# A change to a kernel

A Trainium2 kernel in Tile. Each change is traced through the code before it is run; then its result is given, and at the end why.

## The inputs

From the reference program:

~~~python
D_MODEL = 1024
BATCH = 1
SEQ = 512
DEPTH = 1
GDN_HEADS = 8
GDN_DK = 128
GDN_DV = 128
GDN_CONV = 4
GDN_CHUNK = 64
FOX_HEADS = 8
FOX_DH = 128
FOX_BLOCK = 128
D_FF = 4 * D_MODEL
EPS = 1e-6
GDN_QK_W = GDN_HEADS * GDN_DK
GDN_V_W = GDN_HEADS * GDN_DV
FOX_W = FOX_HEADS * FOX_DH
IN_SPLITS = (GDN_QK_W, GDN_QK_W, GDN_V_W, GDN_V_W, GDN_HEADS, GDN_HEADS,
             FOX_W, FOX_W, FOX_W, FOX_HEADS, D_MODEL, D_MODEL)
N_IN = sum(IN_SPLITS)
kernel_name = "hybrid_gdn_fox_gated_merge_block"
_drawn_inputs = setup_inputs
def setup_inputs(seed: int = 0) -> dict:
    key = jax.random.key(seed)
    ks = jax.random.split(key, 20)
    f32 = jnp.float32
    def nrm(k, shape, fan_in):
        return jax.random.normal(k, shape, f32) * (fan_in ** -0.5)
    def gain(k, shape):
        return 1.0 + 0.02 * jax.random.normal(k, shape, f32)
    dt = jnp.exp(jax.random.uniform(ks[5], (DEPTH, GDN_HEADS), f32,
                                    minval=float(np.log(1e-3)), maxval=float(np.log(1e-1))))
    return {
        "x": jax.random.normal(ks[0], (BATCH, SEQ, D_MODEL), f32),
        "norm_mix_g": gain(ks[1], (DEPTH, D_MODEL)),
        "w_in": nrm(ks[2], (DEPTH, D_MODEL, N_IN), D_MODEL),
        "gdn_conv_w": nrm(ks[3], (DEPTH, GDN_CONV, 2 * GDN_QK_W + GDN_V_W), GDN_CONV),
        "gdn_a_log": jnp.log(jax.random.uniform(ks[4], (DEPTH, GDN_HEADS), f32, minval=1.0, maxval=16.0)),
        "gdn_dt_bias": dt + jnp.log(-jnp.expm1(-dt)),
        "gdn_norm_g": gain(ks[6], (DEPTH, GDN_DV)),
        "fox_q_norm_g": gain(ks[7], (DEPTH, FOX_DH)),
        "fox_k_norm_g": gain(ks[8], (DEPTH, FOX_DH)),
        "fox_f_bias": jax.random.uniform(ks[9], (DEPTH, FOX_HEADS), f32, minval=2.0, maxval=6.0),
        "w_proj_gdn": nrm(ks[10], (DEPTH, GDN_V_W, D_MODEL), GDN_V_W),
        "w_proj_fox": nrm(ks[11], (DEPTH, FOX_W, D_MODEL), FOX_W),
        "w_out": nrm(ks[12], (DEPTH, D_MODEL, D_MODEL), D_MODEL),
        "norm_mlp_g": gain(ks[13], (DEPTH, D_MODEL)),
        "w_up": nrm(ks[14], (DEPTH, D_MODEL, D_FF), D_MODEL),
        "w_down": nrm(ks[15], (DEPTH, D_FF, D_MODEL), D_FF),
    }
def setup_inputs(seed=0):
    import zlib
    import numpy as np
    out = dict(_drawn_inputs(seed))
    spreads = {}
    factors = {'norm_mix_g': 4.378,
     'gdn_norm_g': 8.0,
     'fox_q_norm_g': 8.0,
     'fox_k_norm_g': 8.0,
     'norm_mlp_g': 12.158}
    for name, (base, spread) in spreads.items():
        noise = np.random.default_rng([zlib.crc32(name.encode()), seed]).standard_normal(out[name].shape)
        drawn = base * np.exp(spread * noise) if base else spread * noise
        out[name] = __import__('jax').numpy.asarray(drawn.astype(out[name].dtype))
    for name, factor in factors.items():
        out[name] = (out[name] * factor).astype(out[name].dtype)
    return out
~~~

## The kernel

This version passes the check below. Parts that the changes do not touch are left out, as marked.

~~~python
from contextlib import ExitStack
import concourse.bass as bass
import concourse.tile as tile
from concourse import mybir
from concourse.masks import (make_causal_mask, make_identity,
                             make_lower_triangular, make_upper_triangular)
F32 = mybir.dt.float32
F32R = mybir.dt.float32r
AF = mybir.ActivationFunctionType
ALU = mybir.AluOpType
AX = mybir.AxisListType
PSUM = bass.MemoryType.PSUM
DRAM = bass.MemoryType.DRAM
P = 128
T = 512
D = 1024
KT = D // P
H = 8
NCH = T // P
EPS = 1e-6
NPG = 53
NACC = 12
NB21 = 2
LA_MLP = 3
LA_RAW_MLP = 5
PER_UNIT = 2
PIN = (400, 400, 0)
NMM = 3
NZX = 5
DC = 2
IN_AT = 6
LATE = 2
NFW = 2
NWARM = 10
NZ1 = 5
LA_NEW = 7
LA_RAW = 3
LA_SPLIT = 2
INV_STEP = (2500, 900)
def hybrid_block(tc, a, out):
    nc = tc.nc
    ctx = ExitStack()
    cp = ctx.enter_context(tc.tile_pool(name="cp", bufs=1))
    pgp = ctx.enter_context(tc.tile_pool(name="pgp", bufs=NPG))
    wraw = ctx.enter_context(tc.tile_pool(name="wraw", bufs=3))
    whl = ctx.enter_context(tc.tile_pool(name="whl", bufs=4))
    smp = ctx.enter_context(tc.tile_pool(name="smp", bufs=8))
    drp = ctx.enter_context(tc.tile_pool(name="drp", bufs=1, space=DRAM))
    mix = ExitStack()
    cm = mix.enter_context(tc.tile_pool(name="cm", bufs=1))
    rwp = mix.enter_context(tc.tile_pool(name="rwp", bufs=3))
    atp = mix.enter_context(tc.tile_pool(name="atp", bufs=1))
    sbp = mix.enter_context(tc.tile_pool(name="sbp", bufs=1))
    fxp = mix.enter_context(tc.tile_pool(name="fxp", bufs=2))
    swp = mix.enter_context(tc.tile_pool(name="swp", bufs=2))
    psx = ExitStack()
    pmm = psx.enter_context(tc.tile_pool(name="pmm", bufs=NMM, space=PSUM))
    pat = psx.enter_context(tc.tile_pool(name="pat", bufs=8 - NMM, space=PSUM))
    n_names = [0]
    def nm(s):
        n_names[0] += 1
        return f"{s}_{n_names[0]}"
    TAGS = {"junk": 2, "proj": 4}
    TAGS_OF = {"relu": "proj", "z": "proj", "sg": "proj", "sq": "junk"}
    FOX_TAGS = ("bias", "p", "pTs")
    def page(dt=F32, s="pg"):
        if s in FOX_TAGS:
            return fxp.tile([P, T], dt, tag=s, name=nm(s))
        tag = TAGS_OF.get(s, s)
        if tag in TAGS:
            return pgp.tile([P, T], dt, tag=tag, name=nm(s), bufs=TAGS[tag])
        return pgp.tile([P, T], dt, tag="pg", name=nm(s))
    KEEP = ("ones", "ident", "c_norm_mlp_g", "ss_h", "r2_h")
    def const(shape, s, dt=F32):
        return (cp if s in KEEP else cm).tile(shape, dt, tag=s, name=s)
    def small(n, s="sm"):
        return smp.tile([P, n], F32, tag="sm", name=nm(s))
    mmfree = [f"mm{i}" for i in range(NMM)]
    def mmps(s="mm", keep=False):
        tag = mmfree.pop(0)
        t = pmm.tile([P, T], F32, tag=tag, name=nm(s), bufs=1)
        if keep:
            return t, tag
        mmfree.append(tag)
        return t
    def atps(s="at"):
        return pat.tile([P, T], F32, tag="at", name=nm(s))
    def v3(ap, n):
        return ap.rearrange("p (a b) -> p a b", a=n)
    def bc(ap, n):
        return ap.unsqueeze(2).to_broadcast(list(ap.shape) + [n])
    def cs(c):
        return slice(c * P, (c + 1) * P)
    mm = nc.tensor.matmul
    vec, act, pool = nc.vector, nc.scalar, nc.gpsimd
    def transposes(src, s):
        pt = atps(s)
        for c in range(NCH):
            nc.tensor.transpose(pt[:, cs(c)], src[:, cs(c)], ident)
        return pt
    tasks = []
    def tick():
        for t in list(tasks):
            try:
                next(t)
            except StopIteration:
                tasks.remove(t)
    def finish(*which):
        while any(t in tasks for t in which):
            tick()
    def start(gen):
        tasks.append(gen)
        return gen
    stores = []
    def store_late(dst, src):
        for _ in range(LATE):
            yield
        nc.sync.dma_start(dst, src)
    seq = [("w_ab", 0)] + [("w_z", i) for i in range(NZ1)]
    seq += [("w_gdn", i) for i in range(12)] + [("w_fox", i) for i in range(12)]
    seq += [("w_z", i) for i in range(NZ1, H)] + [("w_gdn", 12 + i) for i in range(12)]
    NST = 7
    STREAM = [("P1", 0), ("P2", 0), ("P5", 0), ("P1", 1), ("P3", 0), ("P6", 0), ("P2", 1), ("P7", 0), ("P5", 1),
              ("P4", 0), ("P3", 1), ("P6", 1)]
    STREAM += [e for c in range(2, NST)
               for e in (("P1", c), ("P2", c), ("P7", c - 1), ("P5", c), ("P4", c - 1), ("P3", c), ("P6", c))]
    STREAM += [(None, 0), ("P7", NST - 1), (None, 1), ("P4", NST - 1)]
    seq += [(p, ("w_st", c, 0)) if p else ("w_pg", c) for p, c in STREAM]
    seq += [("w_pg", i) for i in range(2, KT)] + [("w_pf", i) for i in range(KT)]
    NC, NSUB = 4, 2
    ORDER = ("P1", "P2", "P5", "P3", "P6", "P7", "P4")
    MLP = [("w_o", 0, p, s_) for p, s_ in (("P1", 0), ("P2", 0), ("P1", 1), ("P2", 1))]
    MLP += [(w, 0, p, s_) for w, ps in (("w_o", ORDER[2:]), ("w_u", ORDER[:2])) for p in ps for s_ in range(NSUB)]
    for c in range(NC):
        more = c + 1 < NC
        MLP += [(w, c_, p, s_) for w, c_, p in (
            ("w_u", c, "P5"), ("w_d", c - 1 if more else -1, "P4"), ("w_u", c, "P3"), ("w_u", c, "P6"), ("w_u", c, "P7"),
            ("w_u", c, "P4"), ("w_d", c, "P1"), ("w_d", -1 if more else c - 1, "P4"), ("w_d", c, "P2"), ("w_d", c, "P5"),
            ("w_u", c + 1, "P1"), ("w_d", c, "P3" if more else "P6"), ("w_d", c, "P6" if more else "P3"),
            ("w_u", c + 1, "P2"), ("w_d", c, "P7")) for s_ in range(NSUB) if 0 <= c_ < NC]
    MLP += [("w_d", NC - 1, "P4", s_) for s_ in range(NSUB)]
    FACTOR = {"P1": (0, None), "P2": (3, None), "P5": (1, "P1"), "P6": (2, "P5"), "P3": (2, None), "P7": (1, "P3"),
              "P4": (3, "P6")}
    seq += [(p, (w, c, s_)) for w, c, p, s_ in MLP]
    raws, units = {}, []
    pos = [0]
    factors = {}
    fresh = []
    def load(n):
        nme, i = seq[n]
        if nme in FACTOR:
            w, c, s_ = i
            q, old = FACTOR[nme]
            if old is None:
                if w == "w_st":
                    raw = (swp if nme == "P1" else wraw).tile([P, D], F32, tag="raw", name=nm("sraw"))
                else:
                    raw = fresh[2 if nme == "P2" else s_].tile([P, D], F32, tag="raw", name=nm("draw"))
                nc.sync.dma_start(raw, a[w][c, q, s_])
            else:
                raw = factors[old, i]
                assert seq.index((old, i)) < len(units)
                nc.gpsimd.dma_start(raw, a[w][c, q, s_], accum_op=ALU.add)
            factors[nme, i] = raw
            raws[n] = raw, [slice(0, D)]
            return
        w = 256 if nme == "w_ab" else D
        raw = wraw.tile([P, D], F32, tag="raw", name=nm("raw"))
        cuts = [slice(0, 512), slice(512, D)] if 0 < n < 3 else [slice(0, w)]
# ... lines 170 to 172 left out
    def prefetch_raw(n):
        for m in range(pos[0], min(len(seq), n)):
            if m not in raws:
                load(m)
    def prefetch_new(n):
        for m in range(pos[0], min(len(seq), n)):
            if fresh and m not in raws and seq[m][0] in FACTOR and FACTOR[seq[m][0]][1] is None and seq[m][1][0] != "w_st":
                load(m)
    def prefetch_split(n):
        while len(units) < min(len(seq), n):
            raw, cuts = raws[len(units)]
            hi = whl.tile([P, D], F32R, tag="hi", name=nm("hi"))
            if not units:
# ... lines 186 to 188 left out
                vec.tensor_tensor(h3[:, :, 32:64], r3, h3[:, :, 0:32].bitcast(F32), op=ALU.subtract)
                units.append((hi, None))
                continue
            lo = whl.tile([P, D], F32R, tag="lo", name=nm("lo"))
            for c in cuts:
                act.copy(hi[:, c], raw[:, c])
                vec.tensor_tensor(lo[:, c], raw[:, c], hi[:, c].bitcast(F32), op=ALU.subtract)
            units.append((hi, lo))
    def unit(nme):
        n = pos[0]
        assert seq[n][0] == nme, (seq[n], nme)
        pos[0] += 1
        prefetch_split(n + 1 + LA_SPLIT)
        prefetch_raw(n + 1 + LA_RAW)
        prefetch_new(n + 1 + LA_NEW)
        return units[n]
    def dense(nme, rhi, rlo, cols=P):
        hi, lo = unit(nme)
        ps = mmps()
        o = ps[:cols, :]
        for k in range(KT):
            w = hi[:, k * cols:(k + 1) * cols]
            mm(o, w, rhi(k), start=(k == 0), stop=False)
            mm(o, w, rlo(k), start=False, stop=False)
        tick()
        for k in range(KT):
            mm(o, lo[:, k * cols:(k + 1) * cols], rhi(k), start=False, stop=(k == KT - 1))
        return ps
    def split(src, scale=None, dst=None):
        hi, lo = dst or (page(F32R, "hi")[:, :], page(F32R, "lo")[:, :])
        if scale is None:
            act.copy(hi, src)
            vec.tensor_tensor(lo, src, hi.bitcast(F32), op=ALU.subtract)
        else:
            act.activation(hi, src, AF.Copy, scale=scale)
            vec.scalar_tensor_tensor(lo, src, scale, hi.bitcast(F32),
                                     op0=ALU.mult, op1=ALU.subtract)
        return hi, lo
# ... lines 227 to 233 left out
    make_identity(nc, ident)
    pw = atps("warm")
    for _ in range(NWARM):
        mm(pw[:, 0:P], ones, ones, start=True, stop=True)
    def small_in(name, shape, eng=None):
        t = const(shape, "c_" + name)
        (eng or nc.sync).dma_start(t, a[name])
        return t
    def small_row(name, n):
        t = const([P, n], "c_" + name)
        nc.sync.dma_start(t, a[name].partition_broadcast(P))
        return t
# ... lines 246 to 273 left out
    def rsq(dst, src):
        pool.tensor_tensor(dst, src, expo[:, 0:src.shape[-1]], op=ALU.pow)
    def sumsq(sqs):
        pss = atps("ss")
        for c in range(NCH):
            mm(pss[:, c * 64:(c + 1) * 64], sqs[:, cs(c)], ones[:, 0:64], start=True, stop=True)
        return pss
    def inv_rms(pss, rs, rb):
        for c in range(NCH):
            vec.tensor_scalar(rs[:, c:c + 1], pss[:, c * 64:c * 64 + 1], 1.0 / D, EPS, op0=ALU.mult, op1=ALU.add)
        rsq(rs, rs)
        yield
        prb = atps("rb")
        for c in range(NCH):
            mm(prb[:, cs(c)], rs[:, c:c + 1].to_broadcast([P, P]), ident, start=True, stop=True)
        act.copy(rb, prb)
# ... lines 290 to 292 left out
    def xh(k):
        return xs[k][0]
    def xl(k):
        return xs[k][1]
    def uh(k):
        return uhi[k][:, :]
    def ul(k):
        return ulo[k][:, :]
# ... lines 301 to 303 left out
    for pool_, tag, n in early:
        t = pool_.tile([P, n * T], F32R, tag=tag, name=nm("xs"))
        spots += [t[:, i * T:(i + 1) * T] for i in range(n)]
    sqs = page(s="proj")
    for k in range(KT):
        xs.append(split(xt[k], mix_g[:, k:k + 1], dst=spots[2 * k:2 * k + 2] if k < 3 else None))
        if k < 2:
            prefetch_split(2 + k)
        sq = page(s="sq") if k else sqs
        act.activation(sq, xt[k], AF.Square)
        if k:
            vec.tensor_tensor(sqs, sqs, sq, op=ALU.add)
    first = [unit("w_ab"), unit("w_z"), unit("w_z")]
    fps = [mmps() for _ in first]
    for k in range(KT):
        w = first[0][0][:, k * 64:(k + 1) * 64]
        mm(fps[0][:64, :], w, xh(k), start=(k == 0), stop=False)
        mm(fps[0][:64, :], w, xl(k), start=False, stop=(k == KT - 1))
        for (hi, lo), o in zip(first[1:], fps[1:]):
            mm(o, hi[:, cs(k)], xh(k), start=(k == 0), stop=False)
            mm(o, hi[:, cs(k)], xl(k), start=False, stop=False)
            mm(o, lo[:, cs(k)], xh(k), start=False, stop=(k == KT - 1))
    pss = sumsq(sqs)
    def normalise():
        for k in range(KT):
            pool.tensor_tensor(xt[k], xt[k], rb, op=ALU.mult)
            split(xt[k], mix_g[:, k:k + 1], dst=(uh(k), ul(k)))
            nc.sync.dma_start(ud[k], xt[k])
            if k % 2:
                yield
    ud = drp.tile([KT, P, T], F32, tag="ud", name="ud")
    uforms = {}
    for k in range(4):
        for p, kb, i in (("P1", k, 0), ("P2", k + 4, 0), ("P4", k + 4, 1)):
            uforms[p, k] = uh(kb)[:, i * 256:(i + 1) * 256], ul(kb)[:, i * 256:(i + 1) * 256]
    def factors_u():
        lo, hi = slice(0, 256), slice(256, 512)
        for part in range(2):
# ... lines 342 to 349 left out
            s1, s2 = page(s="ux"), page(s="ux")
            for p in ("P5", "P7", "P6", "P3"):
                yield
                x = s1 if p == "P5" else s2
                for f in range(2):
                    k = 2 * part + f
                    o = slice(f * 256, f * 256 + 256)
                    in0, in1, op = {"P7": (c[k][:, lo], c[k][:, hi], ALU.subtract),
                                    "P5": (c[k][:, hi], c[k + 4][:, hi], ALU.subtract),
                                    "P6": (s1[:, o], c[k][:, lo], ALU.subtract),
                                    "P3": (c[k + 4][:, lo], s2[:, o], ALU.add)}[p]
                    vec.tensor_tensor(x[:, o], in0, in1, op=op)
                xh_, xl_ = split(x)
# ... lines 363 to 373 left out
    rowd = drp.tile([3, NCH, H, P], F32, tag="rowd", name="rowd")
    def rowc(t):
        return t[:, :].unsqueeze(1).to_broadcast([P, NCH, H])
    def gates(ps):
# ... lines 378 to 381 left out
        yield
        pt = atps("abt")
        for c in range(NCH):
            mm(pt[:, c * 32:(c + 1) * 32], abT[:64, cs(c)], blk_id[0:64, :], start=True, stop=True)
        ab = const([P, NCH, 32], "ab")
        vec.tensor_tensor(ab, v3(pt[:, 0:NCH * 32], NCH), bc(rs[:, :], 32), op=ALU.mult)
        act.activation(beta, ab[:, :, 8:16], AF.Exp, scale=-1.0)
        aexp = const([P, H], "aexp")
# ... lines 390 to 416 left out
        yield
        pc = atps("cum")
        mm(pc[:, 0:64], upper, gf[:, :, :].rearrange("p a b -> p (a b)"), start=True, stop=True)
        mm(pc[:, 64:128], ones, gf[:, :, :].rearrange("p a b -> p (a b)"), start=True, stop=True)
# ... lines 421 to 434 left out
        yield
        pt = atps("rowsT")
        nc.tensor.transpose(pt[:96, 0:P], rows[:, :, :, :].rearrange("p k c h -> p (k c h)"), ident)
        rowsT = const([96, P], "rowsT")
        vec.tensor_copy(rowsT, pt[:96, 0:P])
        nc.sync.dma_start(rowd[:, :, :, :].rearrange("k c h t -> (k c h) t"), rowsT)
        vec.tensor_tensor(kds, tot[:, :, 0:8], cum[:, :, 0:8], op=ALU.subtract)
# ... lines 442 to 444 left out
    def row_tile(src, v=None):
        t = rwp.tile([P, T], F32, tag="row", name=nm("row"))
        nc.sync.dma_start(v3(t[:, :], NCH) if v else t, src)
        return t
    def row_page(kind, h):
        return row_tile(rowd[kind, :, h, :].partition_broadcast(P), True)
    G = 4
    NI = G * NCH
    B = 32
    ssqa = const([P, NCH, H], "ssqa")
    oad = drp.tile([H, P, T], F32, tag="oad", name="oad")
    zd = drp.tile([H, P, T], F32, tag="zd", name="zd")
    inverted = [False, False]
    obd = drp.tile([H, P, T], F32, tag="obd", name="obd")
    def uppers(shape=(P, NCH, P)):
        return upper[:, :].unsqueeze(1).to_broadcast(list(shape))
    def decays(g, box, after=None):
        while after is not None and after in tasks:
            yield
        hs = range(g * G, g * G + G)
        brs = {}
        for p in range(0, G, DC):
            pds = {}
            for h in hs[p:p + DC]:
                pds[h] = atps("D")
                for j, gg in enumerate((ghi[:, :, :].bitcast(F32), glo)):
                    gu = page(F32R, "gu")
# ... lines 472 to 483 left out
        for h in hs:
            br = row_page(1, h)
            eb = page(s="eb")
            pool.tensor_tensor(eb, box[h][0], br, op=ALU.mult)
            box[h].append(eb)
            yield
    def project(h, j):
        ps = dense("w_gdn", uh, ul)
        cw = convw[:, h * 3 + j, :]
        y = page(s="conv")
        act.activation(y, ps, AF.Copy, scale=cw[:, 3:4])
        for i in (2, 1, 0):
            s = 3 - i
            vec.scalar_tensor_tensor(y[:, s:], ps[:, :T - s], cw[:, i:i + 1], y[:, s:],
                                     op0=ALU.mult, op1=ALU.add)
        act.activation(y, y, AF.Silu)
        return y
    def squares(src, sums):
        junk = page(s="junk")
        for c in range(NCH):
            act.activation(junk[:, cs(c)], src[:, cs(c)], AF.Square, accum_out=sums[:, c:c + 1])
    def head(h, AT, q, k, v, box, res):
# ... lines 506 to 517 left out
        yield
        pq = transposes(q, "qtm")
        squares(pq, ssqa[:, :, h])
        yield
        pv = transposes(v, "vtm")
# ... lines 523 to 528 left out
        hi_ = h % G
        pkk = atps("kk")
        for c in range(NCH):
            mm(pkk[:, cs(c)], k[:, cs(c)], k[:, cs(c)], start=True, stop=True)
# ... lines 533 to 536 left out
        yield
        pkq = atps("kq")
        for c in range(NCH):
            mm(pkq[:, cs(c)], k[:, cs(c)], q[:, cs(c)], start=True, stop=True)
# ... lines 541 to 547 left out
    HB = B // 2
    x_id = const([P, B * HB], "x_id")
    def invert(AT, rest, ahead):
# ... lines 551 to 555 left out
        E_ = sbp.tile([P, B * B], F32, tag="sub", name=nm("E"))
        vec.transpose(E_[:, :].rearrange("p (c d i) -> p c d i", c=B, d=2),
                      dg[:, :].rearrange("p (i c) -> p c i", i=NI).unsqueeze(2).to_broadcast([P, B, 2, NI]))
        X_ = page(s="X")
# ... lines 560 to 564 left out
        for j in range(B - 1):
            r, n = B - 1 - j, j // 2 + 1
            tmp = smp.tile([P, 144], F32, tag="tmp", name=nm("tmp"), bufs=2)
# ... lines 568 to 578 left out
        XT = page(s="XT")
# ... lines 580 to 582 left out
        X2 = sbp.tile([P, NI, 64], F32, tag="sub", name=nm("X2"))
# ... lines 584 to 603 left out
        pq = atps("Tq")
# ... lines 605 to 609 left out
        for j0 in range(0, NI, 8):
            pq = atps("Q6")
            for i in range(8):
                mm(pq[64:128, i * 64:(i + 1) * 64], AT[0:64, j0 + i, 64:128], X2[0:64, j0 + i, :],
                   start=True, stop=True)
            q6 = page(s="Q6s")
            vec.tensor_copy(q6[64:128, :], pq[64:128, :])
            yield
            pq = atps("T6")
            for i in range(8):
                mm(pq[0:64, i * 64:(i + 1) * 64], q6[64:128, i * 64:(i + 1) * 64], AT[64:128, j0 + i, 64:128],
                   start=True, stop=True)
            act.mul(AT[0:64, j0:j0 + 8, 64:128], v3(pq[0:64, :], 8), -1.0)
        yield
    vec.transpose(x_id[:, :].rearrange("p (r c) -> p c r", c=HB),
                  blk_id[:, :].unsqueeze(2).to_broadcast([P, B, NI]))
    def fetch(g, hd, kind, c):
        t = page(s="hd")
        nc.sync.dma_start(v3(t[:, :], G), hd[kind, c])
        return [t[:, cs(i)] for i in range(G)]
    outs = []
    def gdn_out(g, c, om, junk):
# ... lines 632 to 643 left out
        yield
        pt = transposes(om, "omT")
        vec.scalar_tensor_tensor(z, pt, gdn_g, z, op0=ALU.mult, op1=ALU.mult)
        for _ in range(LATE):
            yield
        nc.sync.dma_start(oad[hs, :, s].rearrange("h p e -> p h e"), v3(z[:, :], G))
    def scan(g, AT, hd, got):
        st = None
        vs, kns, ams = got
        for c in range(NCH):
            s = cs(c)
            if c > 0:
                pw = atps("w")
                for i in range(G):
                    mm(pw[:, cs(i)], ks[i], st[:, cs(i)], start=True, stop=True)
# ... lines 659 to 662 left out
                yield
            pv = atps("v")
            for i in range(G):
                mm(pv[:, cs(i)], AT[:, i * NCH + c, :], vs[i], start=True, stop=True)
# ... lines 667 to 671 left out
            if c < NCH - 1:
                pS = atps("S")
                for i in range(G):
                    mm(pS[:, cs(i)], kns[i], vn[:, cs(i)], start=True, stop=True)
# ... lines 676 to 678 left out
                else:
                    for i in range(G):
                        vec.scalar_tensor_tensor(sn[:, cs(i)], st[:, cs(i)], dec[:, c, g * G + i:g * G + i + 1],
                                                 pS[:, cs(i)], op0=ALU.mult, op1=ALU.add)
            po = atps("o")
            for i in range(G):
                if c > 0:
# ... lines 686 to 691 left out
            if c < NCH - 1:
# ... lines 693 to 695 left out
                qs, ams = fetch(g, hd, 1, c + 1), fetch(g, hd, 4, c + 1)
            outs.append(start(gdn_out(g, c, om, junk)))
            yield
    def group_chain(g, AT, hd, heads):
        while any(t in tasks for t in heads):
            yield
        got = []
        yield from invert(AT, INV_STEP[g], lambda: got.extend(fetch(g, hd, kind, 0) for kind in (3, 2, 4)))
        inverted[g] = True
        yield from scan(g, AT, hd, got)
    def gdn_group(g, box):
        AT = atp.tile([P, NI, P], F32, tag="AT", name=nm("AT"))
        hd = drp.tile([5, NCH, P, G, P], F32, tag=f"hd{g}", name=f"hd{g}")
        hts = []
        for i in range(G):
            h = g * G + i
            ys = []
            for j in range(3):
                ys.append(project(h, j))
                tick()
            hts.append(start(head(h, AT, *ys, box, hd)))
        return start(group_chain(g, AT, hd, hts))
    fq = []
    hold = [False]
    taken = [0]
    at = [0]
    rows_of = {}
    def bias_rows(n):
        if n < len(fq) and n not in rows_of:
            rows_of[n] = row_page(2, fq[n][0])
        return rows_of.get(n)
    def fox_worker(after=None):
        while after is not None and not inverted[after]:
            yield
        while taken[0] < H:
# ... lines 731 to 748 left out
            bias_rows(taken[0])
            ptq = atps("fqT")
            ptk = atps("fkT")
            for tb in range(NCH):
                t = qk[tb // 2]
# ... lines 754 to 765 left out
            for step in range(NCH + 2):
                i = step
                if i < NCH:
# ... lines 769 to 773 left out
                    vec.scalar_tensor_tensor(bias[:, s], nr[:, s], cc[:, i, h:h + 1], caus,
                                             op0=ALU.add, op1=ALU.add)
                    psc = atps("sc")
                    mm(psc[:, :n], qT[:, s], kT[:, :n], start=True, stop=True)
                    sm = small(4, "fsm")
                    pt = page(s="p")
                    vec.tensor_tensor_reduce(out=pt[:, :n], in0=psc[:, :n], in1=bias[:, :n], scale=1.0,
                                             scalar=-3.0e38, op0=ALU.add, op1=ALU.max, accum_out=sm[:, 0:1])
                    vec.tensor_scalar(sm[:, 1:2], sm[:, 0:1], -1.0, None, op0=ALU.mult)
                    act.activation(pt[:, :n], pt[:, :n], AF.Exp, bias=sm[:, 1:2], accum_out=sm[:, 2:3])
                    st[i] = [pt, sm]
                i = step - 1
                if 0 <= i < NCH:
                    n = (i + 1) * P
                    pt, sm = st[i]
                    vec.reciprocal(sm[:, 3:4], sm[:, 2:3])
                    vec.tensor_scalar(pt[:, :n], pt[:, :n], sm[:, 3:4], None, op0=ALU.mult)
                    pT = atps("pT")
                    for c in range(i + 1):
                        nc.tensor.transpose(pT[:, cs(c)], pt[:, cs(c)], ident)
                    pTs = page(s="pTs")
                    act.copy(pTs[:, :n], pT[:, :n])
                    st[i] = pTs
                i = step - 2
                if 0 <= i < NCH:
                    if po is None:
                        po = atps("fo")
                    for c in range(i + 1):
                        mm(po[:, cs(i)], vt[c], st[i][:, cs(c)], start=(c == 0), stop=(c == i))
                yield
            o = page(s="ob")
            act.copy(o, po)
            stores.append(start(store_late(obd[h], o)))
    def fox_pair(hp):
        vts = ([], [])
        for pn in range(3):
# ... lines 810 to 831 left out
            if pn < 2:
                fq.append((2 * hp + pn, pg2, vts[pn]))
            else:
                for v, x in zip(vts, pg2):
                    v += [x[:, cs(c)] for c in range(NCH)]
    def stream(parts, other):
        bank = {}
        def to(c, i, l, b, op=None):
            for f, x in enumerate(parts[c][1](i, l)):
                n = x.shape[-1]
                ps = bank[c, b][0][:, f * n:(f + 1) * n]
                if op is None:
                    act.copy(x, ps)
                else:
                    vec.tensor_tensor(x, x, ps, op=op)
        for p, c in STREAM:
# ... lines 848 to 850 left out
            hi, lo = unit(p)
            b = {"P2": "W", "P5": "V", "P3": "V"}.get(p, "U")
            first = (c, b) not in bank
            if first:
                bank[c, b] = mmps("st", keep=True)
            for t in range(2):
                o = bank[c, b][0][:, t * 256:(t + 1) * 256]
                for x, j in ((hi, 0), (hi, 1), (lo, 0)):
                    for k in range(4):
                        u = uforms[p, k][j]
                        u, w = ((u[:, cs(t)], x[:, k * 256:(k + 1) * 256]) if parts[c][0] else
                                (x[:, (2 * k + t) * P:(2 * k + t + 1) * P], u))
                        mm(o, u, w, start=first and t == 0 and k == 0 and j == 0 and x is hi, stop=x is lo and k == 3,
                           skip_group_check=True)
            done = parts[c][2]
            at[0] = c
            if p == "P1":
                to(c, 0, 0, "U")
            elif p == "P2":
                to(c, 0, 0, "W", ALU.add)
            elif p == "P5":
                to(c, 1, 1, "V")
            elif p == "P3":
                to(c, 0, 1, "V")
            elif p == "P6":
                to(c, 0, 1, "U", ALU.subtract)
            elif p == "P7":
                to(c, 1, 1, "U", ALU.subtract)
                done(1)
            else:
                to(c, 1, 0, "U")
                done(0)
            if p in ("P2", "P3", "P4"):
                mmfree.append(bank[c, b][1])
            tick()
    def fox_chunk(l0, l1):
        ps = {}
        def pages(i, l):
            if (i, l) not in ps:
                ps[i, l] = page(s="fqk")
            return [ps[i, l]]
        def done(l):
            h, v = (l0, l1)[l]
            x = [ps[i, l] for i in range(2)]
            if h is None:
                for j in range(2):
                    v[j].extend(x[tb // 2][:, tb % 2 * 256 + j * P:tb % 2 * 256 + (j + 1) * P] for tb in range(NCH))
            else:
                fq.append((h, x, v))
        return True, pages, done
    def gate_chunk(part, to):
        def pages(i, l):
            while len(to) < 4 * part + 4:
                to.append(page(s="gate"))
            return [x[:, i * 256:(i + 1) * 256] for x in to[4 * part + 2 * l:4 * part + 2 * l + 2]]
        def done(l):
            pass
        return False, pages, done
# ... lines 909 to 942 left out
    def lst(ts_, j):
        return lambda k: ts_[k][j]
    oa = []
    def outputs_in():
        while at[0] < IN_AT or ch1 in tasks or any(t in tasks for t in (*outs, *fws, *stores)):
            yield
        for n in range(KT):
            act.activation(sga[n], sga[n], AF.Sigmoid)
            oa.append(split(row_tile(oad[n])))
            if n % 2:
                yield
    def outputs_in2():
        for n in range(KT):
            act.activation(mg[n], mg[n], AF.Sigmoid)
            obs.append(split(row_tile(obd[n])))
            yield
    ot = start(outputs_in())
    obs = []
    sga, ma, mg = [], [], []
    def merge_gdn():
        if ot in tasks:
            finish(*fws, ot)
        ps = dense("w_pg", lst(oa, 0), lst(oa, 1))
        n = len(ma)
        vec.tensor_tensor(sga[n], ps, sga[n], op=ALU.mult)
        ma.append(sga[n])
        tick()
    v45, v67 = ([], []), ([], [])
# ... lines 971 to 976 left out
    finish(ot2)
    mix.close()
    fresh[:] = [wraw, ctx.enter_context(tc.tile_pool(name="draw", bufs=3)),
                ctx.enter_context(tc.tile_pool(name="draw2", bufs=NB21))]
    accp = ctx.enter_context(tc.tile_pool(name="accp", bufs=NACC))
    def accpage(s):
        return accp.tile([P, T], F32, tag="acc", name=nm(s))
    def quarters(s):
        return [{(i, j): page(s=s) for j in range(2) for i in range(2)} for _ in range(NSUB)]
    def of_half(pg_, f):
        return pg_[:, f * 256:(f + 1) * 256]
    class Pinned:
        def __init__(self, eng, pinned):
            self.eng, self.pinned = eng, pinned
        def __getattr__(self, op):
            f = getattr(self.eng, op)
            return (lambda *args, **kw: tc.keep_in_program_order(f(*args, **kw))) if self.pinned[0] else f
# ... lines 994 to 996 left out
    SUMS = (("P5", "a"), ("P5", "b"), ("P6", "a"), ("P3", "a"), ("P3", "b"), ("P6", "b"), ("P7", "a"), ("P7", "b"),
            ("P4", "a"), ("P4", "b"))
    def form_task(q, res, p, s_, steps):
        if "a" in steps:
            x = {"P1": (0, 0), "P2": (0, 1), "P4": (1, 1)}.get(p)
            if x is not None:
                x = q[x]
            elif p == "P7":
                x = q[1, 0]
                pvec.tensor_tensor(x, q[0, 0], x, op=ALU.subtract)
            else:
                x = accpage("s")
                if p == "P5":
                    pvec.tensor_tensor(x, q[1, 0], q[1, 1], op=ALU.subtract)
                elif p == "P6":
                    pvec.tensor_tensor(x, res["P5", s_, "x"], q[0, 0], op=ALU.subtract)
                else:
                    pvec.tensor_tensor(x, q[0, 1], res["P6", s_, "x"], op=ALU.add)
            hi = page(F32R, "shi")
            pact.copy(hi, x)
            res[p, s_, "x"], res[p, s_, "hi"] = x, hi
        if "b" in steps:
            hi = res[p, s_, "hi"]
            lo = page(F32R, "slo")
            pvec.tensor_tensor(lo, res[p, s_, "x"], hi[:, :].bitcast(F32), op=ALU.subtract)
            res[p, s_] = hi, lo
    def forms_later(qs, res, steps, parts=range(NSUB), front=False):
        new = [(form_task, qs[s_], res, p, s_, st) for p, st in steps for s_ in parts]
        later[:] = new + later if front else later + new
    def cost(task):
        f, *args = task
        if f is count:
            return 0
        return 0 if f is form_task and args[2] in ("P1", "P2", "P4") and args[4] == "a" else 1
    def next_task():
        f, *args = later.pop(0)
        f(*args)
    merged = quarters("m")
    mforms = {}
    for n in range(KT):
        s_, j, f = n // 4, n // 2 % 2, n % 2
        ps = dense("w_pf", lst(obs, 0), lst(obs, 1))
        sg = mg[n]
        vec.tensor_tensor(sg, ps, sg, op=ALU.mult)
        for i in range(2):
            pool.tensor_tensor(of_half(merged[s_][i, j], f), of_half(sg, i), of_half(ma[n], i), op=ALU.add)
        if n == 3:
            forms_later(merged, mforms, (("P1", "a"), ("P1", "b"), ("P2", "a"), ("P2", "b")) + SUMS[:6], (0,))
        for _ in range(2 if n >= 4 else 0):
            next_task()
    forms_later(merged, mforms, (("P1", "a"), ("P1", "b"), ("P2", "a"), ("P2", "b")) + SUMS[:6], (1,))
    forms_later(merged, mforms, SUMS[6:])
    psx.close()
    pat = ctx.enter_context(tc.tile_pool(name="pall", bufs=8, space=PSUM))
    BANKS = {"P1": ("U", True), "P2": ("W", True), "P5": ("V", True), "P6": ("U", False), "P3": ("V", False),
             "P7": ("U", False), "P4": ("U", False)}
    accs = [[accpage("acc") for _ in range(2)] for _ in range(NCH)]
    for tb in range(NCH):
        for l in range(2):
            nc.sync.dma_start(accs[tb][l], a["x"][tb][:, l * T:(l + 1) * T])
    banks_of, left = {}, {}
    def apart(w, c):
        return w == "w_o" or (w, c) == ("w_d", NC - 1)
    def banks(w, c, p, s_):
        b, first = ("X", True) if apart(w, c) and p == "P4" else BANKS[p]
        if first and s_ == 0:
            banks_of[w, c, b] = [atps("mlp"), atps("mlp")]
        return banks_of[w, c, b], first
    def tokens_product(c, p, s_, form, ps, first):
        whi, wlo = units[pos[0] - 1]
        shi, slo = form
        for t in range(2):
            for f in range(2):
                wh, wl = whi[:, f * T:(f + 1) * T], wlo[:, f * T:(f + 1) * T]
                k = slice(f * 256 + t * P, f * 256 + (t + 1) * P)
                last = s_ == NSUB - 1 and f == 1
                ppe.matmul(ps[t], shi[:, k], wh, start=first and s_ == 0 and f == 0, stop=False, skip_group_check=True)
                ppe.matmul(ps[t], slo[:, k], wh, start=False, stop=False, skip_group_check=True)
                ppe.matmul(ps[t], shi[:, k], wl, start=False, stop=last, skip_group_check=True)
    def add_task(acc, ps, op, by=None):
        if by is None:
            pvec.tensor_tensor(acc, acc, ps, op=op)
        else:
            pvec.scalar_tensor_tensor(acc, ps, by, acc, op0=ALU.mult, op1=ALU.add)
    def count(w, c, i, l, done):
        n = left[w, c, i, l] = left.get((w, c, i, l), 0) + 1
        if n == (1 if not apart(w, c) and (i, l) == (1, 0) else 2):
            done(i, l)
    def add_product(w, c, p, ps, done):
        add, sub = ALU.add, ALU.subtract
        for i, l, op in {"P1": [(0, 0, add)], "P2": [(0, 0, add)], "P5": [(1, 1, add)], "P3": [(0, 1, add)],
                         "P6": [(0, 1, sub)], "P7": [(1, 1, sub)] + ([(1, 0, add)] if apart(w, c) else []),
                         "P4": [(1, 0, add)]}[p]:
            for t in range(2):
                tb = 2 * i + t
                by = () if w == "w_o" else (r2_h[:, 1 if op == sub else 0, tb:tb + 1],)
                yield (add_task, accs[tb][l], ps[t], op) + by
            yield count, w, c, i, l, done
    hq = quarters("hq")
    hforms = {}
    ss_h = const([P, NCH, 2], "ss_h")
    r2_h = const([P, 2, NCH], "r2_h")
    before = []
    ready = [2, 2]
    def h_done(i, l):
        before.append((turn_h, i, l))
    def squares_h(i, l):
        for t in range(2):
            junk = page(s="junk")
            pact.activation(junk, accs[2 * i + t][l], AF.Square, accum_out=ss_h[:, 2 * i + t, l:l + 1])
    def factor_h():
        r, m = r2_h[:, 0, :], r2_h[:, 1, :]
        pvec.tensor_tensor(r, ss_h[:, :, 0], ss_h[:, :, 1], op=ALU.add)
        pvec.tensor_scalar(r, r, 1.0 / D, EPS, op0=ALU.mult, op1=ALU.add)
        pvec.reciprocal(r, r)
        pvec.tensor_scalar(m, r, -1.0, None, op0=ALU.mult)
    def turn_h(i, l):
        for j in range(2):
            pt = atps("hnT")
            for f in range(2):
                for t in range(2):
                    ppe.transpose(pt[:, f * 256 + t * P:f * 256 + (t + 1) * P], accs[2 * i + t][l][:, cs(2 * j + f)],
                                  ident)
            for f in range(2):
                n = 4 * l + 2 * j + f
                pact.activation(of_half(hq[l][i, j], f), of_half(pt, f), AF.Copy, scale=mlp_g[:, n:n + 1])
        squares_h(i, l)
        ready[i] -= 1
        if not ready[i]:
            forms_later(hq, hforms, SUMS if i else (("P1", "a"), ("P1", "b"), ("P2", "a"), ("P2", "b")), front=True)
        if not any(ready):
            later.append((factor_h,))
    mlp = {}
    def evict(p, q, ps):
        if p == "P1":
            pact.copy(q[0, 0], ps)
        elif p == "P5":
            pact.copy(q[1, 1], ps)
        elif p == "P3":
            pact.copy(q[0, 1], ps)
        elif p == "P4":
            pact.activation(q[1, 0], ps, AF.Relu)
            pact.activation(q[1, 0], q[1, 0], AF.Square)
        else:
            x, op = {"P2": (q[0, 0], ALU.add), "P6": (q[0, 1], ALU.subtract), "P7": (q[1, 1], ALU.subtract)}[p]
            pvec.tensor_tensor(x, x, ps, op=op)
            pact.activation(x, x, AF.Relu)
            pact.activation(x, x, AF.Square)
    def blocks_product(c, p, s_, forms, ps, first):
        whi, wlo = units[pos[0] - 1]
        for j in range(2):
            for f in range(2):
                o = of_half(ps[s_], f)
                for part, wx in ((0, whi), (1, whi), (0, wlo)):
                    for kb in (2 * j, 2 * j + 1):
                        ppe.matmul(o, wx[:, (2 * kb + f) * P:(2 * kb + f + 1) * P], of_half(forms[j][part], kb % 2),
                                   start=first and f == 0 and part == 0 and wx is whi and kb == 0,
                                   stop=wx is wlo and kb == 3, skip_group_check=True)
    def give(i, l):
        for tb in (2 * i, 2 * i + 1):
            nc.sync.dma_start(out[tb][:, l * T:(l + 1) * T], accs[tb][l])
    MADE = {"P2": (("P1", "a"), ("P1", "b")), "P6": (("P2", "a"), ("P2", "b")), "P4": SUMS}
    evicted = []
    for k, (w, c, p, s_) in enumerate(MLP):
        for pin, first in zip(pins, PIN):
            pin[0] = k >= first
        used = 0
        for f, *args in before:
            f(*args)
        del before[:]
        n = pos[0]
        pos[0] += 1
        new = range(len(units), min(len(seq), n + 1 + LA_MLP))
        for m in new:
            hi, lo = whl.tile([P, D], F32R, tag="hi", name=nm("hi")), whl.tile([P, D], F32R, tag="lo", name=nm("lo"))
            pact.copy(hi, raws[m][0])
            units.append((hi, lo))
        for f, *args in evicted:
            f(*args)
            used += f is add_task or (f is evict and args[0] in ("P2", "P6", "P7"))
        for m in new:
            hi, lo = units[m]
            pvec.tensor_tensor(lo, raws[m][0], hi[:, :].bitcast(F32), op=ALU.subtract)
        prefetch_raw(n + 1 + LA_RAW_MLP)
        prefetch_new(n + 1 + LA_NEW)
        res = {"w_o": mforms, "w_u": hforms}.get(w) or mlp[c][1]
        needs = [(p, s_)] if w != "w_u" else [(p, j) for j in range(NSUB)]
        while any(k not in res for k in needs) or later and used + cost(later[0]) <= (3 if w == "w_o" else 3 if w == "w_u" and c == 0 else PER_UNIT):
            used += cost(later[0])
            next_task()
        ps, first = banks(w, c, p, s_)
        if w == "w_u":
            if p == "P1" and s_ == 0:
                mlp[c] = quarters("act"), {}
            qs, forms = mlp[c]
            blocks_product(c, p, s_, [hforms[k] for k in needs], ps, first)
            evicted = [(evict, p, qs[s_], ps[s_])]
            if s_ == NSUB - 1 and p in MADE:
                steps = MADE[p]
                if p == "P4" and c == NC - 1:
                    steps = sorted(steps, key=lambda st: ("P5", "P6", "P3", "P7", "P4").index(st[0]))
                evicted.append((forms_later, qs, forms, steps))
        else:
            tokens_product(c, p, s_, res[p, s_], ps, first)
            done = h_done if w == "w_o" else give if c == NC - 1 else lambda i, l: None
            evicted = list(add_product(w, c, p, ps, done)) if s_ == NSUB - 1 else []
    for f, *args in evicted:
        f(*args)
    assert not tasks and pos[0] == len(seq)
    ctx.close()
def _layout(inputs):
    import numpy as np
    f = {k: np.asarray(v) for k, v in inputs.items()}
    c = np.ascontiguousarray
    def units(w):
        n = w.shape[1] // P
        return c(w.reshape(KT, P, n, P).transpose(2, 1, 0, 3).reshape(n, P, D))
    w = f["w_in"][0]
    o = {}
    x = f["x"][0]
    o["xT"] = c(x.T.reshape(KT, P, T))
    ab = np.zeros((D, 32), w.dtype)
    ab[:, 0:16] = w[:, 4096:4112]
    ab[:, 16:24] = w[:, 7184:7192]
    o["w_ab"] = c(ab.reshape(KT, P, 32).transpose(1, 0, 2).reshape(1, P, KT * 32))
    qkv = w[:, 0:3072].reshape(D, 3, H, P).transpose(0, 2, 1, 3).reshape(D, 3072)
    o["w_gdn"] = units(qkv)
    o["conv"] = c(f["gdn_conv_w"][0].reshape(4, 3, H, P).transpose(3, 2, 1, 0).reshape(P, 24, 4))
    fx = w[:, 4112:7184].reshape(D, 3, H, P)
    pan = []
    for hp in range(2):
        for h in (2 * hp, 2 * hp + 1):
            pan.append(np.concatenate([fx[:, 0, h], fx[:, 1, h]], axis=1))
        pan.append(np.concatenate([fx[:, 2, 2 * hp], fx[:, 2, 2 * hp + 1]], axis=1))
    o["w_fox"] = c(np.stack(pan).reshape(6, 2, 4, P, 256).transpose(0, 1, 3, 2, 4).reshape(12, P, D))
    q, k, v = [[fx[:, j, h] for h in range(H)] for j in range(3)]
    st = [np.concatenate(b, axis=1) for b in
# ... lines 1234 to 1242 left out
    def tokens_quarters(w):
        n = w.shape[0] // D
        wq = w.reshape(n, 2, 2, 2, P, 2, T)
        return c(np.stack([wq[:, :, j, :, :, l] for j, l in quarters], 1).transpose(0, 1, 2, 4, 3, 5)
                 .reshape(n, 4, 2, P, D))
    o["w_o"] = tokens_quarters(f["w_out"][0])
    o["w_d"] = tokens_quarters(f["w_down"][0])
    wq = f["w_up"][0].reshape(2, 2, 2, P, 4, 2, 2, 2, P)
    o["w_u"] = c(np.stack([wq[:, j, :, :, :, :, l] for j, l in quarters], 0)
                 .transpose(4, 0, 5, 3, 1, 2, 6, 7).reshape(4, 4, 2, P, D))
    o["x"] = c(x.reshape(NCH, P, D))
# ... lines 1254 to 1261 left out
def kernel(**inputs):
# ... lines 1263 to 1267 left out
    aps = {n: nc.dram_tensor(n, v.shape, mybir.dt.from_np(v.dtype), kind="ExternalInput").ap()
           for n, v in arrays.items()}
    out = nc.dram_tensor("out", (NCH, P, D), F32, kind="ExternalOutput").ap()
    with tile.TileContext(nc, schedule_with_timeline_sim=True) as tc:
        hybrid_block(tc, aps, out)
    r = _run(nc, [arrays], core_ids=[0])
    return np.asarray(r.results[0]["out"]).reshape(1, T, D)
~~~

## The check

Each version is built for the chip and then run in the instruction-level simulator with its race detector on. The run must end, and the outputs must be finite and agree with the reference within bounds. A version can fail by a data race, a semaphore race, a deadlock, NaN or inf, wrong values, a read of memory that it has not written, or a refusal by the build. The simulator fills memory that was never written with NaN and refuses most reads of bytes that still belong to an earlier tile. Tile gives a tile its slot at its first write; tiles of one tag take their slots in the order in which the code first writes them, while other ready work may be reordered; a deadlock over slots is found when the kernel is built.

## Change 1, to the kernel above

~~~diff
--- before.py
+++ after.py
@@ -53,9 +53,8 @@
     sbp = mix.enter_context(tc.tile_pool(name="sbp", bufs=1))
     fxp = mix.enter_context(tc.tile_pool(name="fxp", bufs=2))
     swp = mix.enter_context(tc.tile_pool(name="swp", bufs=2))
-    psx = ExitStack()
-    pmm = psx.enter_context(tc.tile_pool(name="pmm", bufs=NMM, space=PSUM))
-    pat = psx.enter_context(tc.tile_pool(name="pat", bufs=8 - NMM, space=PSUM))
+    pmm = ctx.enter_context(tc.tile_pool(name="pmm", bufs=NMM, space=PSUM))
+    pat = ctx.enter_context(tc.tile_pool(name="pat", bufs=8 - NMM, space=PSUM))
     n_names = [0]
     def nm(s):
         n_names[0] += 1
@@ -135,8 +134,8 @@
         more = c + 1 < NC
         MLP += [(w, c_, p, s_) for w, c_, p in (
             ("w_u", c, "P5"), ("w_d", c - 1 if more else -1, "P4"), ("w_u", c, "P3"), ("w_u", c, "P6"), ("w_u", c, "P7"),
-            ("w_u", c, "P4"), ("w_d", c, "P1"), ("w_d", -1 if more else c - 1, "P4"), ("w_d", c, "P2"), ("w_d", c, "P5"),
-            ("w_u", c + 1, "P1"), ("w_d", c, "P3" if more else "P6"), ("w_d", c, "P6" if more else "P3"),
+            ("w_u", c, "P4"), ("w_d", c, "P1"), ("w_d", -1 if more else c - 1, "P4"), ("w_d", c, "P2" if more else "P5"),
+            ("w_d", c, "P5" if more else "P2"), ("w_u", c + 1, "P1"), ("w_d", c, "P3" if more else "P6"), ("w_d", c, "P6" if more else "P3"),
             ("w_u", c + 1, "P2"), ("w_d", c, "P7")) for s_ in range(NSUB) if 0 <= c_ < NC]
     MLP += [("w_d", NC - 1, "P4", s_) for s_ in range(NSUB)]
     FACTOR = {"P1": (0, None), "P2": (3, None), "P5": (1, "P1"), "P6": (2, "P5"), "P3": (2, None), "P7": (1, "P3"),
@@ -1046,8 +1045,11 @@
             next_task()
     forms_later(merged, mforms, (("P1", "a"), ("P1", "b"), ("P2", "a"), ("P2", "b")) + SUMS[:6], (1,))
     forms_later(merged, mforms, SUMS[6:])
-    psx.close()
-    pat = ctx.enter_context(tc.tile_pool(name="pall", bufs=8, space=PSUM))
+    n_banks = [0]
+    def mlpps(s):
+        i = n_banks[0] % 8
+        n_banks[0] += 1
+        return atps(s) if i < 8 - NMM else pmm.tile([P, T], F32, tag=mmfree[i - 8 + NMM], name=nm(s), bufs=1)
     BANKS = {"P1": ("U", True), "P2": ("W", True), "P5": ("V", True), "P6": ("U", False), "P3": ("V", False),
              "P7": ("U", False), "P4": ("U", False)}
     accs = [[accpage("acc") for _ in range(2)] for _ in range(NCH)]
@@ -1060,7 +1062,7 @@
     def banks(w, c, p, s_):
         b, first = ("X", True) if apart(w, c) and p == "P4" else BANKS[p]
         if first and s_ == 0:
-            banks_of[w, c, b] = [atps("mlp"), atps("mlp")]
+            banks_of[w, c, b] = [mlpps("mlp"), mlpps("mlp")]
         return banks_of[w, c, b], first
     def tokens_product(c, p, s_, form, ps, first):
         whi, wlo = units[pos[0] - 1]
@@ -1112,7 +1114,7 @@
         pvec.tensor_scalar(m, r, -1.0, None, op0=ALU.mult)
     def turn_h(i, l):
         for j in range(2):
-            pt = atps("hnT")
+            pt = mlpps("hnT")
             for f in range(2):
                 for t in range(2):
                     ppe.transpose(pt[:, f * 256 + t * P:f * 256 + (t + 1) * P], accs[2 * i + t][l][:, cs(2 * j + f)],
~~~

### Trace

1. The hunks, in order.
 - Pools: `psx` goes. `pmm` (tags mm0 to mm2, `bufs=1` each) and `pat` (tag "at", 5 slots) now live in `ctx` to the end.
 - `MLP`: when `more` is false (c = 3), `w_d` P5 comes before P2. Touches `seq` positions, raw tiles, banks and forms of the last chunk.
 - `psx.close()` and the 8-slot pool "pall" go. `mlpps` counts calls modulo 8: i of 0 to 4 takes `atps`, and i of 5, 6, 7 takes a fixed tag `mmfree[0..2]` with `bufs=1`.
 - `banks`: each pair comes from `mlpps` in place of `atps`.
 - `turn_h`: `pt` comes from `mlpps`.

2. Pool lifetime and space. `NMM` = 3 one-bank tags plus 8 - 3 = 5 slots makes 8 banks of [128, 512] fp32, 2 KiB each. The Trainium skill's PSUM page gives 8 banks per partition, so PSUM is exactly full and no other PSUM pool is opened now. `mix.close()` previously ran while `psx` was still open, so PSUM outliving `mix` is no new nesting. Space closes.

3. Does `mmfree` hold three names when `mlpps` indexes it? `dense` goes through `mmps` without `keep`, which pops and appends at once. `stream` keeps a tag per (chunk, bank) and returns it at P2 (W), P3 (V) and P4 (U). Each of the seven chunks in `STREAM` has all three parts, so three names are back. Nothing in the MLP loop pops them, so i = 5, 6, 7 name three fixed, distinct tags throughout.

4. The order swap, weights. In c = 3 the order is now P1, `w_d` 2 P4, P5, P2, P6, P3, P7, P4, two units each. P5 s0 at position x accumulates onto P1 s0 at x-4. `prefetch_raw(n + 1 + LA_RAW_MLP)` reaches it at n = x-5, when `len(units)` is n+4 = x-1, so `assert seq.index((old, i)) < len(units)` holds and the P1 split precedes the accumulate. P6 now stands 4 behind P5, where it stood 2 behind before. This closes.

5. The order swap, forms and sums. `needs` pulls tasks until (P5, s) is in `res`, and the c = 3 steps are sorted with P5 first, so the loop ends. P5 adds to (1,1) and P2 to (0,0). Every `count` for chunk 3 fires at 2 because `apart` is true, so `give` still follows both products of each target. P5 and P2 issue two add tasks each, so the task budget is unchanged. This closes too.

6. Now the rotation by hand. `MLP` step numbers: `w_o` takes 0 to 13, `w_u` 0 P1 14-15, P2 16-17, P5 18-19, P3 20-21, P6 22-23, P7 24-25, P4 26-27, `w_d` 0 P1 28-29, P2 30-31, P5 32-33, `w_u` 1 P1 34-35, `w_d` 0 P3 36-37, P6 38-39, `w_u` 1 P2 40-41, `w_d` 0 P7 42-43, `w_u` 1 P5 44-45, `w_d` 0 P4 46-47.
 First trips: `w_o` U is calls 0, 1 and W is 2, 3 (all at). V is 4 (at) and 5 (first mm tag, called A). `turn_h(0,0)` at step 5 is 6, 7 (tags B, C). `turn_h(0,1)` at step 11 is 8, 9. X at step 12 is 10, 11. `turn_h(1,1)` at step 13 is 12 and 13 (A).
 Tag A held `w_o` V[1], whose last product P3 is added at step 8. That reuse is free.

7. Continuing. `w_u` 0 U at step 14 is calls 14, 15 (B, C), after the transposes of step 5 were copied out. `turn_h(1,0)` at step 15 is 16, 17. `w_u` 0 W is 18, 19, and V is 20 and 21 (A).
 `w_d` 0 U at step 28 is 22, 23: 22 mod 8 = 6 and 23 mod 8 = 7, tags B and C. Their holder, `w_u` 0 U, has its last eviction (P4 s1) in the evicted loop of step 28, before that step's product. Still sound.

8. Middle trip. `w_d` 0 W is 24, 25 and V is 26, 27. `w_u` 1 U is 28 (at) and 29 (A), where A was last `w_u` 0 V[1], finished with P3 by step 22. `w_u` 1 W at step 40 is 30, 31: 30 mod 8 = 6, 31 mod 8 = 7, tags B and C again.
 Is `w_d` 0 U finished by step 40? `BANKS` gives `"P7": ("U", False)` and `"P4": ("U", False)`, and `apart("w_d", 0)` is false because c is not 3. So `banks_of["w_d", 0, "U"]` is written by P7 at steps 42-43 and by P4 at 46-47, and read by `add_task` up to step 48. It is not finished.

9. Could the scheduler run those later accesses first? The new tile in tag B has one slot, so the first matmul of `w_u` 1 P2 waits for the release of `w_d` 0 U, which depends on all its accessors, including the P4 matmuls and adds. The rows of `pins` are set by `pin[0] = k >= first` with `PIN = (400, 400, 0)`. `MLP` has 14 + 56 + 56 = 126 entries, so two pins never set and one is set from step 0. The lines that build `pins` are left out, so which engine is pinned is not printed. Each case is tested.
 - If it is `ppe`: the `w_u` 1 P2 matmuls (40-41) precede the `w_d` 0 P7 and P4 matmuls (42-47) in kept program order, yet wait for them. Cycle.
 - If it is `pvec`: the P2 evict `pvec.tensor_tensor(x, x, ps, op=op)` needs the step 40 matmul and precedes the P4 `add_task`, which the release needs. Cycle.
 - If it is `pact`: the Relu in that evict precedes the `pact.copy(hi, raws[m][0])` of unit 46, which feeds the P4 matmul. Cycle.
 The wait cannot be met in any of the three.

10. Did the earlier code avoid this? "pall" gave 8 interchangeable slots, so `w_u` 1 W could take whichever pair had been freed, such as that of `w_d` 0 W. The modulo counter instead names the pair still held across one full turn of four pairs. That accounts for the difference without any hidden line.

11. Remaining places, briefly. The operands of `mlpps` tiles are fp32 [128, 512] in PSUM, written by TensorE and read by ScalarE and VectorE, which the Trainium skill's PSUM page allows. Each group's first product still has `start`, so no accumulation rule changes. Later chunks repeat the U-then-four-pairs pattern (`w_d` 1 U to `w_u` 2 W), but the first instance is already fatal.

12. Weighing. The reordering of P5 and P2 and the pool lifetimes hold. The certain fault is the reuse of tags B and C by `w_u` 1 W at step 40 while `w_d` 0 U still has P7 and P4 to come. It needs no timing, and a slot cycle of this kind is found when the kernel is built. The forecast is a deadlock over PSUM slots.

Verdict before the run: it deadlocks (chance of passing: 4 in 100).

### Result

The version deadlocked.

~~~text
DeadlockException: Deadlock detected!
Tile draw_1585_8927 (needed by I-8928, InstDMACopy from kernel.py::158) is waiting for a slot of tag 'raw' of pool 'draw2' (bufs=2); all of that tag's slots are held by draw_1539_8641, draw_1542_8674.
Tile mlp_1503_8332 (needed by I-8334, InstMatmult from kernel.py::992) is waiting for a slot of tag 'mm1' of pool 'pmm' (bufs=1); all of that tag's slots are held by mlp_1439_8032.
Tile draw_1533_8576 (needed by I-8577, InstDMACopy from kernel.py::158) is waiting for a slot of tag 'raw' of pool 'wraw' (bufs=3); all of that tag's slots are held by draw_1405_7772, draw_1431_7989, draw_1507_8366.
Tile hi_1505_8358 (needed by I-8360, InstTensorCopy from kernel.py::1174) is waiting for a slot of tag 'hi' of pool 'whl' (bufs=4); all of that tag's slots are held by hi_1489_8258, hi_1493_8281, hi_1495_8300, hi_1501_8325.
Tile draw_1536_8608 (needed by I-8609, InstDMACopy from kernel.py::158) is waiting for a slot of tag 'raw' of pool 'draw' (bufs=3); all of that tag's slots are held by draw_1412_7816, draw_1434_8022, draw_1511_8402.
If the tiles on a line above must be live at the same time, raise bufs= for their tag or give some of them another tag.
  line 1273, in kernel: with tile.TileContext(nc, schedule_with_timeline_sim=True) as tc:
~~~

## Trying a fix

Steps 8 and 9 found it: `mlp_1503` waits for `mm1`, held by `mlp_1439`, as `w_u` 1 W waits behind `w_d` 0 U; the draw and hi lines follow likely from that stall. Repair: fixed tags only for W and V[1], whose holders finish earlier.

~~~diff
--- before.py
+++ after.py
@@ -1046,9 +1046,6 @@
     forms_later(merged, mforms, (("P1", "a"), ("P1", "b"), ("P2", "a"), ("P2", "b")) + SUMS[:6], (1,))
     forms_later(merged, mforms, SUMS[6:])
-    n_banks = [0]
-    def mlpps(s):
-        i = n_banks[0] % 8
-        n_banks[0] += 1
-        return atps(s) if i < 8 - NMM else pmm.tile([P, T], F32, tag=mmfree[i - 8 + NMM], name=nm(s), bufs=1)
+    def mlpps(s, i=None):
+        return atps(s) if i is None else pmm.tile([P, T], F32, tag=mmfree[i], name=nm(s), bufs=1)
     BANKS = {"P1": ("U", True), "P2": ("W", True), "P5": ("V", True), "P6": ("U", False), "P3": ("V", False),
              "P7": ("U", False), "P4": ("U", False)}
@@ -1063,5 +1060,5 @@
         b, first = ("X", True) if apart(w, c) and p == "P4" else BANKS[p]
         if first and s_ == 0:
-            banks_of[w, c, b] = [mlpps("mlp"), mlpps("mlp")]
+            banks_of[w, c, b] = [mlpps("mlp", i) for i in {"W": (0, 1), "V": (None, 2)}.get(b, (None, None))]
         return banks_of[w, c, b], first
     def tokens_product(c, p, s_, form, ps, first):
~~~

Each W, and each V, is read out before the next one starts, so the fixed tags wait only on earlier work. The "at" tiles peak at five: `w_d` 0 U, `w_u` 1 U and one V, exactly its five slots; `hnT` and X come at lower counts. PSUM stays at eight banks. The risk is that exact fit, or a second fault in the reordered last chunk, whose raw tiles and sums also wait only backwards. Chance of passing: 88 in 100.

The patched version passed the check.

The run confirms that the build now orders every instruction and that the outputs agree; the patched version was not run on a chip. The patch cures the fault and keeps the two long-lived pools and the swapped P5 and P2. It gives up some freedom: a new W, or the second V bank, can wait only for its fixed bank, even when another is free. No run tested the swap alone.

## Why change 1 failed

The rule, from the code and the settled Tile behaviour: a tile's slot passes on only after every access of that tile, and a one-slot tag offers no other slot.

On a chip. The build stops while the instructions are being ordered, so no program exists and nothing reaches a chip.

The trace in hindsight. The forecast of a deadlock was right, and by the right cause. Steps 8 and 9 decided it, and the call numbers, step numbers and the 126 entries of `MLP` hold when recounted.

Step 9 could not see the lines that build `pins` and tried three cases. The message places the matmul at line 992, likely the `keep_in_program_order` line of `Pinned`, so the `ppe` case is the one that fits. Step 11's repeat holds, though not on a fixed tag: `w_d` 1 U (calls 34 and 35), `w_u` 2 U (40 and 41) and `w_u` 2 W (42 and 43) all fall to `pat`, six tiles held at once for its five slots; it was not run alone.

The pass of the patched version bears out that the bank assignment was the fault: it changes only that, and the swapped order and pool lifetimes stay, as steps 2, 4 and 5 had judged.

To carry over. When a rotating counter over fixed one-buffer tags replaces a pool of interchangeable slots, list every allocation in order and check that the tile one full turn back can have its last write and read without waiting, through data or kept program order, for the new tile's first write. Include tiles that are accumulated into long after they are allocated.
